# A change to a kernel

A Trainium2 kernel in Tile for eight cores. Each change is traced through the code before it is run; then its result is given, and at the end why.

## The inputs

From the reference program:

~~~python
D_MODEL = 2048
BATCH = 1
SEQ = 256
DEPTH = 2
CHUNK = 64
N_META = 16
D_FF = 4 * D_MODEL
MIX_WIDTH = D_MODEL
POOL_WIDTH = MIX_WIDTH // 2
POOL_WINDOWS = (2, 4, 8, 16)
POOL_GROUP = POOL_WIDTH // len(POOL_WINDOWS)
SSM_WIDTH = MIX_WIDTH - POOL_WIDTH
SSM_GROUP_CH = 16
SSM_GROUPS = SSM_WIDTH // SSM_GROUP_CH
SSM_STATE = 64
DT_MIN = 0.001
DT_MAX = 0.1
HEAD_DIM = 128
N_HEADS = D_MODEL // HEAD_DIM
N_KV_HEADS = 4
KV_GROUP = N_HEADS // N_KV_HEADS
IDX_HEADS = 16
IDX_DIM = 64
ROPE_THETA = 500000.0
ROPE_FRAC = 4
TOPK_MAX = 256
Q_BLOCK = 128
EPS = 1e-6
N_EVEN = (DEPTH + 1) // 2
N_ODD = DEPTH // 2
Q_W = N_HEADS * HEAD_DIM
KV_W = N_KV_HEADS * HEAD_DIM
IQ_W = IDX_HEADS * IDX_DIM
C_IN_WIDTH = Q_W + 2 * KV_W + IQ_W + IDX_DIM + IDX_HEADS
kernel_name = 'hybrid_pool_s5_dsa_block'
_drawn_inputs = setup_float32
def setup_float32(seed: int = 0) -> dict:
    key = jax.random.key(0)
    ks = jax.random.split(key, 24)
    f32 = jnp.float32
    def nrm(k, shape, s):
        return jax.random.normal(k, shape, f32) * s
    n_idx = jnp.arange(SSM_STATE, dtype=f32)
    return {
        'x': nrm(ks[0], (BATCH, SEQ, D_MODEL), 1.0),
        'meta': nrm(ks[1], (N_META, D_MODEL), 1.0),
        'norm_g': 1.0 + nrm(ks[2], (DEPTH, 4, D_MODEL), 0.02),
        'ab_w_in': nrm(ks[3], (N_EVEN, D_MODEL, MIX_WIDTH), D_MODEL ** -0.5),
        'pool_w': nrm(ks[4], (N_EVEN, len(POOL_WINDOWS), POOL_GROUP, POOL_GROUP), POOL_GROUP ** -0.5),
        'pool_scale': 1.0 + nrm(ks[5], (N_EVEN, POOL_WIDTH), 0.02),
        's5_lambda_re': -0.5 + nrm(ks[6], (N_EVEN, SSM_GROUPS, SSM_STATE), 0.01),
        's5_lambda_im': math.pi * n_idx + nrm(ks[7], (N_EVEN, SSM_GROUPS, SSM_STATE), 0.01),
        's5_log_dt': jax.random.uniform(ks[8], (N_EVEN, SSM_GROUPS), f32, math.log(DT_MIN), math.log(DT_MAX)),
        's5_b_re': nrm(ks[9], (N_EVEN, SSM_GROUPS, SSM_STATE, SSM_GROUP_CH), (2.0 * SSM_GROUP_CH) ** -0.5),
        's5_b_im': nrm(ks[10], (N_EVEN, SSM_GROUPS, SSM_STATE, SSM_GROUP_CH), (2.0 * SSM_GROUP_CH) ** -0.5),
        's5_c_re': nrm(ks[11], (N_EVEN, SSM_GROUPS, SSM_GROUP_CH, SSM_STATE), (2.0 * SSM_STATE) ** -0.5),
        's5_c_im': nrm(ks[12], (N_EVEN, SSM_GROUPS, SSM_GROUP_CH, SSM_STATE), (2.0 * SSM_STATE) ** -0.5),
        's5_d': nrm(ks[13], (N_EVEN, SSM_GROUPS, SSM_GROUP_CH), 1.0),
        's5_w_glu': nrm(ks[14], (N_EVEN, SSM_WIDTH, SSM_WIDTH), SSM_WIDTH ** -0.5),
        'ab_w_out': nrm(ks[15], (N_EVEN, MIX_WIDTH, D_MODEL), MIX_WIDTH ** -0.5),
        'c_w_in': nrm(ks[16], (N_ODD, D_MODEL, C_IN_WIDTH), D_MODEL ** -0.5),
        'c_w_out': nrm(ks[17], (N_ODD, Q_W, D_MODEL), Q_W ** -0.5),
        'mlp_w1': nrm(ks[18], (DEPTH, D_MODEL, D_FF), D_MODEL ** -0.5),
        'mlp_w2': nrm(ks[19], (DEPTH, D_FF, D_MODEL), D_FF ** -0.5),
    }
def setup_float32(seed=0):
    import zlib
    import numpy as np
    out = dict(_drawn_inputs(seed))
    spreads = {}
    factors = {}
    for name, (base, spread) in spreads.items():
        noise = np.random.default_rng([zlib.crc32(name.encode()), seed]).standard_normal(out[name].shape)
        drawn = base * np.exp(spread * noise) if base else spread * noise
        out[name] = __import__('jax').numpy.asarray(drawn.astype(out[name].dtype))
    for name, factor in factors.items():
        out[name] = (out[name] * factor).astype(out[name].dtype)
    return out
def setup_inputs():
    return {k: jnp.asarray(v).astype(jnp.bfloat16) for k, v in setup_float32(0).items()}
~~~

## The kernel

This version passes the check below. Parts that the changes do not touch are left out, as marked.

~~~python
import math
import numpy as np
import ml_dtypes
from concourse import mybir
import concourse.bass as bass
AF = mybir.ActivationFunctionType
OP = mybir.AluOpType
AX = mybir.AxisListType
bf = mybir.dt.bfloat16
hf = mybir.dt.float16
f32 = mybir.dt.float32
ALL = ("core_a", "core_b", "hbm")
G8 = [list(range(8))]
NB = ml_dtypes.bfloat16
T, TX, NM, KT = 272, 256, 16, 16
EPS = 1e-6
NC = 68
L = 4
def input_shard_spec():
    return {
        "x": (None, ALL, None),
        "meta": (ALL, None),
# ... lines 23 to 37 left out
def exch_pos():
    pos = []
    for h in range(2):
        for r in range(8):
            pos.append(2 * r + h)
            pos += [16 + 32 * r + 16 * h + j for j in range(16)]
    return np.array(pos)
def constants():
    pos = exch_pos()
    ident = np.eye(128, dtype=np.float32)
# ... lines 48 to 51 left out
    p64 = np.zeros((128, 128), np.float32)
# ... lines 53 to 57 left out
    for d in (128, 64):
# ... lines 59 to 66 left out
        tabs += [np.tile(c, (128 // d, 1)), np.tile(s, (128 // d, 1))]
    cb = np.concatenate([ident, p128, p64], axis=1).astype(NB)
    ct = np.concatenate(tabs, axis=1).astype(np.float16)
    idx = np.concatenate([np.arange(L + 1), L * np.arange(NC)]).astype(np.float32)
    cf = np.tile(idx[None, :], (128, 1)).astype(np.float32)
# ... lines 72 to 94 left out
def kernel(tc, ins, outs):
    from contextlib import ExitStack
    with ExitStack() as st:
        _kernel(tc, ins, outs, st)
def _kernel(tc, ins, outs, st):
    nc = tc.nc
    V, S, P, PE, SP = nc.vector, nc.scalar, nc.gpsimd, nc.tensor, nc.sync
# ... lines 102 to 107 left out
    def ps(dt=f32):
        cnt[0] += 1
        return pp.tile([128, 512 if dt == f32 else 1024], dt, name=f"ps{cnt[0]}", tag="ps")
    early = tc.sbuf_pool(name="early", bufs=1)
    cur = [early.__enter__()]
    def sb(shape, dt, name, tag=None):
        return cur[0].tile(shape, dt, name=name, tag=tag or name)
    def keep(shape, dt, name):
        return pool.tile(shape, dt, name=name)
    def mm(out, l, r, start, stop, **k):
        PE.matmul(out, l, r, start=start, stop=stop, **k)
    fz = pool.tile([128, 512], hf, name="fz")
    fbank = fp.tile([128, 512], f32, name="fbank")
    def fill(n):
        for _ in range(n):
            PE.matmul(fbank[:], fz[:, 0:128], fz[:], start=True, stop=True)
    tog = [0]
    def evac(out, in_):
        tog[0] += 1
        if tog[0] % 2:
            V.tensor_copy(out, in_)
        else:
            S.copy(out, in_)
# ... lines 131 to 150 left out
    SP.dma_start(out=xown[0:32, :], in_=ins["x"][0])
    SP.dma_start(out=xown[32:34, :], in_=ins["meta"][:, :])
    SP.dma_start(out=cf[:], in_=cf_d[:, :])
    S.dma_start(out=cb[:, 0:128], in_=cb_d[:, 0:128])
    lamraw = sb([8, 128], bf, "lamraw")
    S.dma_start(out=lamraw[0:4, :], in_=ins["s5_lambda_re"].rearrange("o (j e) n -> (o j) (e n)", e=2))
    S.dma_start(out=lamraw[4:8, :], in_=ins["s5_lambda_im"].rearrange("o (j e) n -> (o j) (e n)", e=2))
    S.dma_start(out=ngraw[:], in_=ins["norm_g"].rearrange("l i (k p) -> (l i k) p", p=128))
# ... lines 159 to 168 left out
        SP.dma_start(out=craw[:, ri, 0, :], in_=ins[c][0].rearrange("g c n -> (g c) n"))
    SP.dma_start(out=ws, in_=wiv[:, :, bass.ds(pid * 128 + 1024, 128)])
    dcol = sb([128, 1], bf, "dcol")
    SP.dma_start(out=dcol[:], in_=ins["s5_d"].rearrange("o g c -> (g c) o"))
    pscol = sb([128, 1], bf, "pscol")
    SP.dma_start(out=pscol[:], in_=ins["pool_scale"].rearrange("o c -> c o"))
# ... lines 175 to 178 left out
    def gate(ap):
        i = ngate[0]
        ngate[0] += 1
        w = 2 if ap.dtype == f32 else 1
        o = gate_t[0:1, 2 * i : 2 * i + w]
        SP.dma_start(out=o.bitcast(ap.dtype) if ap.dtype != hf else o, in_=ap)
    loads = []
    def pump(ap, n=1):
        if loads:
            gate(ap)
        for _ in range(n):
            if loads:
                loads.pop(0)()
    def add(out, in_):
        loads.append(lambda: SP.dma_start(out=out, in_=in_))
    def load_w1(l):
        v = ins["mlp_w1"][l].rearrange("(k p) c -> p k c", p=128)
        for q in range(8):
            add(w1t[:, 2 * q : 2 * q + 2, :], v[:, 2 * q : 2 * q + 2, :])
    def load_w2(l):
        v = ins["mlp_w2"][l].rearrange("(k p) c -> p k c", p=128)
        for q in range(8):
            add(w2t[:, q, :], v[:, q, :])
    ident = cb[:, 0:128]
    p128 = cb[:, 128:256]
    p64 = cb[:, 256:384]
    c128, s128, c64, s64 = (
        ctb[:, T * i : T * (i + 1)].rearrange("p (h r j) -> p h r j", h=2, r=8) for i in range(4)
    )
    ybuf = keep([128, 8, T], hf, "ybuf")
    rsb2 = keep([128, 2, 8, KT * 17], hf, "rsb2")
    rsb = [rsb2[:, h] for h in range(2)]
    agb2 = keep([128, 8, 2, KT * 17], hf, "agb2")
    agb = [agb2[:, :, h, :] for h in range(2)]
    rsc = [rsb2[:, h, :, 0 : KT * 16] for h in range(2)]
    rbuf2 = keep([128, 8, 2, 17], f32, "rbuf2")
    rbuf = [rbuf2[:, :, h, :] for h in range(2)]
    scb = keep([128, 2, T], f32, "scb")
    mbuf = keep([128, 2, T], bf, "mbuf")
    obuf = [agb2[:].bitcast(bf).rearrange("p a h b -> p (a h b)")[:, 2048 * h : 2048 * h + 2048] for h in range(2)]
    shared = [t[:] for t in [ybuf, rsb2, scb, mbuf, agb2, rbuf2]]
    cc = st.enter_context(tc.collective(replica_groups=G8, shared_outs=shared, sems=44))
    sem = iter(cc.sems)
    def a2a(out, in_, pat="R p S f -> S p R f"):
        s = next(sem)
        inc = cc.remote_dma_broadcast_einops(out, in_, remote_sem=s, rearrange=pat)
        cc.wait_inc(s, inc, acquire=[out])
    def gather(out, in_, pat="R p f -> S p R f"):
        s = next(sem)
        inc = cc.remote_dma_broadcast_einops(out, in_, remote_sem=s, repeat=pat)
        cc.wait_inc(s, inc, acquire=[out])
# ... lines 230 to 232 left out
    warm = keep([1, 4], f32, "warm")
# ... lines 234 to 267 left out
    gate(xs[0:1, 0, 0, 0:1])
    SP.dma_start(out=wp, in_=wiv[:, :, bass.ds((pid // 2) * 256, 256)])
    dl = sb([128, 2, 4], f32, "dl")
    V.tensor_tensor(dl[:], lam[:], dt[:].unsqueeze(1).to_broadcast([128, 2, 4]), op=OP.mult)
    NI = L + 1 + NC
    marg = sb([128, 4, L + 1], f32, "marg")
    V.tensor_tensor(
        marg[:],
        dl[:, 0, :].unsqueeze(2).to_broadcast([128, 4, L + 1]),
        cf[:, 0 : L + 1].unsqueeze(1).to_broadcast([128, 4, L + 1]),
        op=OP.mult,
    )
    mag = sb([128, 4, L + 1], f32, "mag")
    S.activation(mag[:], marg[:], AF.Exp)
    sqx = sb([128, 2, KT, 17], bf, "sqx")
    S.activation(sqx[:, :, :, 1:17], xx, AF.Square)
    S.activation(sqx[:, :, :, 0], xm, AF.Square)
    S.copy(craw[:, :, 1, :], craw[:, :, 0, :])
    dlp = sb([128, 4], f32, "dlp")
    V.tensor_scalar(dlp[:], dl[:, 1, :], 1.0 / (2 * math.pi), None, op0=OP.mult)
    ang = sb([128, 2, 4, NI], f32, "ang")
    V.tensor_tensor(
        ang[:, 1],
        dlp[:].unsqueeze(2).to_broadcast([128, 4, NI]),
        cf[:].unsqueeze(1).to_broadcast([128, 4, NI]),
        op=OP.mult,
    )
    V.tensor_scalar(ang[:, 0], ang[:, 1], 0.25, None, op0=OP.add)
    MAGIC = 1.5 * 2**23
    rnd = sb([128, 2, 4, NI], f32, "rnd")
    V.tensor_scalar(rnd[:], ang[:], MAGIC, MAGIC, op0=OP.add, op1=OP.subtract)
    V.tensor_tensor(ang[:], ang[:], rnd[:], op=OP.subtract)
    trig = sb([128, 2, 4, NI], f32, "trig")
    S.activation(trig[:], ang[:], AF.Sin, scale=6.283185)
    fill(3)
    xms = ps()
    for k in range(KT):
        mm(xms[:, 0:34], mean1[:], sqx[:, :, k, :], k == 0, k == KT - 1)
    xr = sb([128, 2, 17], f32, "xr")
    S.activation(xr[:].rearrange("p h j -> p (h j)"), xms[:, 0:34], AF.Sqrt, bias=epsc[:])
    cps = ps(bf)
    for ri in range(2):
        PE.transpose(cps[:, ri * 128 : ri * 128 + 128], craw[:, ri].rearrange("p d n -> p (d n)"), ident)
    tcnt = [0]
    def tt(a, b, op, shape=(128, 4), eng=None, dt_=f32):
        tcnt[0] += 1
        o = sb(list(shape), dt_, f"tt{tcnt[0]}")
        (eng or V).tensor_tensor(o[:], a, b, op=op)
        return o
    sq2 = tt(lam[:], lam[:], OP.mult, (128, 2, 4))
    den = tt(sq2[:, 0], sq2[:, 1], OP.add)
    V.reciprocal(den[:], den[:])
    lamd = tt(lam[:], den[:].unsqueeze(1).to_broadcast([128, 2, 4]), OP.mult, (128, 2, 4))
    pw2 = sb([128, 2, 4, L + 1], f32, "pw2")
    V.tensor_tensor(
        pw2[:], mag[:].unsqueeze(1).to_broadcast([128, 2, 4, L + 1]), trig[:, :, :, 0 : L + 1], op=OP.mult
    )
    pw_re, pw_im = pw2[:, 0], pw2[:, 1]
    z2 = sb([128, 2, 4], f32, "z2")
    V.tensor_scalar(z2[:, 0], pw2[:, 0, :, 1], 1.0, None, op0=OP.subtract)
    V.tensor_copy(z2[:, 1], pw2[:, 1, :, 1])
    fa = tt(z2[:], lamd[:, 0].unsqueeze(1).to_broadcast([128, 2, 4]), OP.mult, (128, 2, 4))
    fb = tt(z2[:], lamd[:, 1].unsqueeze(1).to_broadcast([128, 2, 4]), OP.mult, (128, 2, 4))
    fre = tt(fa[:, 0], fb[:, 1], OP.add)
    fim = tt(fa[:, 1], fb[:, 0], OP.subtract)
    V.reciprocal(xr[:], xr[:])
    gather(rbuf2[:].rearrange("p r h j -> p r (h j)"), xr[:].rearrange("p h j -> p (h j)"))
    B4 = (128, 2, 4, 16)
    bx = tt(braw[:], fre[:].unsqueeze(1).unsqueeze(3).to_broadcast(list(B4)), OP.mult, B4)
    by = tt(braw[:], fim[:].unsqueeze(1).unsqueeze(3).to_broadcast(list(B4)), OP.mult, B4)
    bre = tt(bx[:, 0], by[:, 1], OP.subtract, (128, 4, 16))
    bim = tt(bx[:, 1], by[:, 0], OP.add, (128, 4, 16))
    def powers(t, n):
        return t[:, :, 0:n].rearrange("p j k -> p k j").unsqueeze(3).to_broadcast([128, n, 4, 16])
    def over_k(t, n):
        return t.unsqueeze(1).to_broadcast([128, n, 4, 16])
    gate(xr[0:1, 0, 0:1])
    SP.dma_start(out=cb[:, 128:], in_=cb_d[:, 128:])
    SP.dma_start(out=ctb[:], in_=ct_d[:, :])
    SP.dma_start(out=pgt[:].rearrange("p a b -> p (a b)"), in_=pg_d[bass.ds((pid // 2) * 128, 128), :])
    SP.dma_start(out=pw, in_=ins["pool_w"][0, 0].rearrange("(k p) c -> p k c", p=128))
    SP.dma_start(out=wg, in_=ins["s5_w_glu"][0].rearrange("(k p) c -> p k c", p=128))
    for i in range(2):
        SP.dma_start(out=wo[:, i, :], in_=ins["ab_w_out"][0][bass.ds(pid * 128 + 1024 * i, 128), :])
    load_w1(0)
    load_w2(0)
    for _ in range(3):
        loads.pop(0)()
    dec = sb([128, 2, 4, NC], f32, "dec")
    for i in range(2):
        P.tensor_copy(dec[:, i], mag[:, :, L : L + 1].to_broadcast([128, 4, NC]))
    P.memset(dec[:, :, :, 0], 0.0)
    cn = sb([128, 2, 4, 16], f32, "cn")
    cpv = cps[:, 0:256].rearrange("p (i j e c) -> p i j e c", i=2, j=4, e=2)
    for e in range(2):
        r = slice(64 * e, 64 * e + 64)
        S.copy(cn[r, 0], cpv[r, 0, :, e, :])
        S.mul(cn[r, 1], cpv[r, 1, :, e, :], -1.0)
    S.activation(warm[:, 0:1], epsc[0:1, :], AF.Gelu_apprx_tanh)
    hres = keep([128, 2, KT, 17], f32, "hres")
    S.copy(hres[:, :, :, 1:17], xx)
# ... lines 369 to 374 left out
    for e in range(2):
        r = slice(64 * e, 64 * e + 64)
        P.tensor_tensor(caexp[r, 0, :, :, e, :], q1[r], q2[r], op=OP.add)
        P.tensor_tensor(caexp[r, 1, :, :, e, :], q3[r], q4[r], op=OP.subtract)
    W4 = (128, L, 4, 16)
# ... lines 380 to 383 left out
    for e in range(2):
        r = slice(64 * e, 64 * e + 64)
        V.tensor_tensor(wexp[r, 0, :, :, e, :], m1[r], m2[r], op=OP.subtract)
        V.tensor_tensor(wexp[r, 1, :, :, e, :], m3[r], m4[r], op=OP.add)
    cs16 = sb([128, 2, 4, NC], hf, "cs16")
    S.copy(cs16[:], trig[:, :, :, L + 1 :])
# ... lines 390 to 392 left out
    V.tensor_copy(pscf[:], pscol[:])
    av = [agb[h].rearrange("p r (k j) -> p r k j", k=KT) for h in range(2)]
    fill(8)
    ups = ps()
    for h in range(2):
        for k in range(KT):
            mm(ups[:, 136 * h : 136 * h + 136], ws[:, k, :], av[h][:, :, k, :], k == 0, k == KT - 1)
    wl = sb([128, 2, L, 128], hf, "wl")
    wps = ps(hf)
# ... lines 402 to 406 left out
    usf = us[:].rearrange("p c s -> p (c s)")
    def to_natural(dst, h):
        m_ = dst[:, 0:16].rearrange("p (r h) -> p h r", h=2)[:, h]
        x_ = dst[:, 16:T].rearrange("p (r h j) -> p h r j", r=8, h=2)[:, h]
        return m_, x_
    for h in range(2):
        m_, x_ = to_natural(usf, h)
        uv = ups[:, 136 * h : 136 * h + 136].rearrange("p (r j) -> p r j", r=8)
        V.tensor_tensor(m_, uv[:, :, 0], rbuf[h][:, :, 0], op=OP.mult)
        V.tensor_tensor(x_, uv[:, :, 1:17], rbuf[h][:, :, 1:17], op=OP.mult)
    V.tensor_copy(wl[:, 0].rearrange("p k m -> p (k m)"), wps[:, 0:512])
    S.copy(wl[:, 1].rearrange("p k m -> p (k m)"), wps[:, 512:1024])
# ... lines 419 to 421 left out
    for j in range(4):
        s_ = ps()
        sps.append(s_)
        for ri in range(2):
            for s in range(L):
                mm(
                    s_[:, ri * NC : (ri + 1) * NC],
                    wl[32 * j : 32 * j + 32, ri, L - 1 - s, :],
# ... lines 430 to 435 left out
    for j in range(4):
        for ri in range(2):
            mm(
                kps[32 * j : 32 * j + 32, 0 : L * 32],
                wexp[:, ri, 0, j].rearrange("p e c -> p (e c)"),
# ... lines 441 to 450 left out
    for c in range(2):
        tp = ps()
        ups2.append(tp)
        for h in range(2):
            for k in range(KT):
                mm(tp[:, 136 * h : 136 * h + 136], wp[:, k, c * 128 : c * 128 + 128], av[h][:, :, k, :], k == 0, k == KT - 1)
    wrot = sb([128, 2, 4, NC], f32, "wrot")
    for j in range(4):
        v = sps[j][:, 0 : 2 * NC].rearrange("p (i c) -> p i c", i=2)
        t1 = wk.tile([128, 2, NC], f32, name="t1")
        t2 = wk.tile([128, 2, NC], f32, name="t2")
        V.tensor_tensor(t1[:], v, cosr[:, j, :].unsqueeze(1).to_broadcast([128, 2, NC]), op=OP.mult)
        V.tensor_tensor(t2[:], v, sinr[:, j, :].unsqueeze(1).to_broadcast([128, 2, NC]), op=OP.mult)
        V.tensor_tensor(wrot[:, 0, j, :], t1[:, 0, :], t2[:, 1, :], op=OP.add)
        V.tensor_tensor(wrot[:, 1, j, :], t1[:, 1, :], t2[:, 0, :], op=OP.subtract)
    V.tensor_tensor_scan(
# ... lines 467 to 470 left out
        op0=OP.mult,
        op1=OP.add,
    )
    V.scalar_tensor_tensor(kl[:, 0, :], ident, dcf[:, 0:1], kl[:, 0, :], op0=OP.mult, op1=OP.add)
    hst = sb([128, 2, 4, NC], hf, "hst")
    u1 = sb([128, 2, 4, NC], hf, "u1")
    u2 = sb([128, 2, 4, NC], hf, "u2")
    V.tensor_tensor(u1[:], gsc[:], cs16[:, 0].unsqueeze(1).to_broadcast([128, 2, 4, NC]), op=OP.mult)
    V.tensor_tensor(u2[:], gsc[:], cs16[:, 1].unsqueeze(1).to_broadcast([128, 2, 4, NC]), op=OP.mult)
    V.tensor_tensor(hst[:, 0], u1[:, 0], u2[:, 1], op=OP.subtract)
    V.tensor_tensor(hst[:, 1], u1[:, 1], u2[:, 0], op=OP.add)
    yps = ps()
    yv = yps[:, 0:T].rearrange("p (c s) -> p c s", s=L)
    for lag in range(L):
        mm(yv[:, :, lag:L], kl[:, lag, :], us[:, :, 0 : L - lag], lag == 0, False, skip_group_check=True)
    for s in range(L):
        for j in range(4):
            for ri in range(2):
                mm(
                    yv[32 * j : 32 * j + 32, 1:NC, s],
                    caexp[:, ri, s + 1, j].rearrange("p e c -> p (e c)"),
# ... lines 492 to 498 left out
    for h in range(2):
        m_, x_ = to_natural(yps, h)
        S.activation(ysend[:, h, :, 0], m_, AF.Gelu_apprx_tanh)
        S.activation(ysend[:, h, :, 1:17], x_, AF.Gelu_apprx_tanh)
    gather(ybuf[:], ysend[:].rearrange("p h r j -> p (h r j)"))
    pump(ysend[0:1, 0, 0, 0:1], 4)
    for c in range(2):
        tp = ups2[c]
        for h in range(2):
            V.tensor_tensor(
                upT[:, c, h, :].rearrange("p (r j) -> p r j", r=8),
                tp[:, 136 * h : 136 * h + 136].rearrange("p (r j) -> p r j", r=8),
                rbuf[h],
                op=OP.mult,
            )
# ... lines 514 to 520 left out
    S.copy(utok[0:16, 2, :], tp[0:16, 512:768])
    fill(3)
    diff = sb([128, 2, T], hf, "diff")
    for c in range(2):
        tp = ps()
        cs = slice(c * 128, c * 128 + 128)
        mm(tp[:, 0:T], utok[:, 0, cs], pgt[:, 0, :], True, False)
        mm(tp[:, 0:T], utok[:, 1, cs], pgt[:, 1, :], False, False)
        mm(tp[:, 0:T], utok[0:16, 2, cs], pgt[0:16, 2, :], False, True)
        evac(diff[:, c, :], tp[:, 0:T])
    fill(3)
    tp = ps()
    for c in range(2):
        mm(tp[:, 0:T], pw[:, c, :], diff[:, c, :], c == 0, c == 1)
    ypool = sb([128, T], hf, "ypool")
    V.tensor_scalar(ypool[:], tp[:, 0:T], pscf[:, 0:1], None, op0=OP.mult)
    yhalf = sb([128, T], hf, "yhalf")
    V.tensor_scalar(yhalf[:], ysend[:].rearrange("p h r j -> p (h r j)"), 0.5, None, op0=OP.mult)
    fill(5)
    zps = ps()
    for r in range(8):
        mm(zps[:, 0:T], wg[:, r, :], ybuf[:, r, :], r == 0, r == 7)
    th = sb([128, T], hf, "th")
    S.activation(th[:], zps[:, 0:T], AF.Tanh, scale=0.5)
    yg = sb([128, T], hf, "yg")
    V.scalar_tensor_tensor(yg[:], th[:], 1.0, yhalf[:], op0=OP.add, op1=OP.mult)
    S.activation(warm[:, 1:2], epsc[0:1, :], AF.Sqrt)
    def run(main, *sides):
        sides = list(sides)
        n = 0
        for _ in main:
            n += 1
            for it in sides:
                if n >= it[0]:
                    next(it[1], None)
        for it in sides:
            for _ in it[1]:
                pass
    def groups(n, g):
        return [(i, min(g, n - i)) for i in range(0, n, g)]
    def project(h, nt, kts, lhs, rhs, recv, tag, pumps=(), cuts=(KT,)):
        n = 8 * nt
        c0 = 0
        send = wk.tile([128, 8, KT, nt], hf, name=f"send{tag}", tag="send")
        for m0, g in groups(KT, 512 // n):
            t_ = ps()
            for i in range(g):
                for k in range(kts):
                    mm(t_[:, i * n : (i + 1) * n], lhs(k, m0 + i), rhs(k), k == 0, k == kts - 1)
                if i < g - 1:
                    yield
# ... lines 572 to 575 left out
            if m0 in pumps:
                pump(send[0:1, 0, m0, 0:1], pumps[m0])
            if m0 + g in cuts:
                c1 = m0 + g
                a2a(recv[:, :, c0 * nt : c1 * nt], send[:, :, c0:c1, :].rearrange("p s m j -> p s (m j)"))
                c0 = c1
            yield
    last = [None]
    def gains(l, gi):
        return gT[:, l, gi, :].unsqueeze(2)
    def rsqrt(src, nt, tag):
        r_ = wk.tile([128, nt], f32, name=f"r{tag}", tag="r", bufs=4)
        S.activation(r_[:], src, AF.Sqrt, bias=epsc[:])
        V.reciprocal(r_[:], r_[:])
        return r_
    def residual(
        h, nt, recv, l, gi, res, hn, tag, nxt=None, out=None, rout=None, pads=2, lp=(0, 0), cuts=(KT,), gcuts=(KT,)
    ):
        S3 = [128, KT, nt]
        def parts(c):
            return [(a, b, [128, b - a, nt]) for a, b in zip((0,) + tuple(c), c)]
        if nxt:
            gg = wk.tile([128, KT], f32, name=f"gg{tag}", tag="gg")
            V.tensor_tensor(gg[:], gT[:, l, gi, :], gT[:, nxt[0], nxt[1], :], op=OP.mult)
            rg = wk.tile(S3, f32, name=f"rg{tag}", tag="rg")
            V.tensor_tensor(rg[:], res, gains(*nxt).to_broadcast(S3), op=OP.mult)
        yield
        mp = ps()
        mv = mp[:, 0 : KT * nt].rearrange("p (k j) -> p k j", k=KT)
        sq = wk.tile(S3, bf, name=f"sq{tag}", tag="sq")
        mg = wk.tile(S3, f32, name=f"mg{tag}", tag="mg")
        if nxt:
            mgg = wk.tile(S3, f32, name=f"mgg{tag}", tag="mgg")
        for a, b, sh in parts(cuts):
            for r in range(8):
                mm(mp[:, a * nt : b * nt], ident, recv[:, r, a * nt : b * nt], r == 0, r == 7)
            S.activation(sq[:, a:b], mv[:, a:b], AF.Square)
            if nxt:
                V.tensor_tensor(mgg[:, a:b], mv[:, a:b], gg[:, a:b].unsqueeze(2).to_broadcast(sh), op=OP.mult)
            if b < KT:
                V.tensor_tensor(mg[:, a:b], mv[:, a:b], gains(l, gi)[:, a:b].to_broadcast(sh), op=OP.mult)
                yield
        if lp[0]:
            pump(sq[0:1, 0, 0:1], lp[0])
        V.tensor_tensor(mg[:, a:b], mv[:, a:b], gains(l, gi)[:, a:b].to_broadcast(sh), op=OP.mult)
        yield
        t_ = ps()
        for k in range(KT):
            mm(t_[:, 0:nt], mean1[:], sq[:, k, :], k == 0, k == KT - 1)
        r_ = rsqrt(t_[:, 0:nt], nt, tag)
        if nxt:
            a_ = wk.tile(S3, hf, name=f"as{tag}", tag="as")
            for a, b, sh in parts(gcuts):
                V.tensor_tensor(mgg[:, a:b], mgg[:, a:b], r_[:].unsqueeze(1).to_broadcast(sh), op=OP.mult)
                V.tensor_tensor(a_[:, a:b], mgg[:, a:b], rg[:, a:b], op=OP.add)
                gather(out[:, :, a * nt : b * nt], a_[:, a:b].rearrange("p k j -> p (k j)"))
            yield
            gcuts = (KT,)
        for a, b, sh in parts(gcuts):
            V.tensor_tensor(mg[:, a:b], mg[:, a:b], r_[:].unsqueeze(1).to_broadcast(sh), op=OP.mult)
            V.tensor_tensor(hn[:, a:b], mg[:, a:b], res[:, a:b], op=OP.add)
        if nxt:
            sq = wk.tile(S3, bf, name=f"sr{tag}", tag="sq")
            S.activation(sq[:], hn, AF.Square)
        yield
        for _ in range(pads):
            yield
        if nxt:
            t_ = ps()
            for k in range(KT):
                mm(t_[:, 0:nt], mean1[:], sq[:, k, :], k == 0, k == KT - 1)
            r_ = rsqrt(t_[:, 0:nt], nt, tag + "r")
            gather(rout, r_[:])
            last[0] = r_[0:1, 0:1]
            yield
    def mlp_up(h, nt, src, rb, f_, tag, pumps=(), cuts=(0, KT)):
        n = 8 * nt
        v = src.rearrange("p r (k j) -> p r k j", k=KT)
        for m0, g in groups(8, 512 // n):
            t_ = ps()
            for a, b in zip(cuts, cuts[1:]) if m0 == 0 else [(0, KT)]:
                for i in range(g):
                    for k in range(a, b):
                        m = m0 + i
                        mm(
                            t_[:, i * n : (i + 1) * n],
                            w1t[:, k, m * 128 : m * 128 + 128],
                            v[:, :, k, :],
                            k == 0 and (i == 0 or m0 > 0 or len(cuts) == 2),
                            k == KT - 1,
                            skip_group_check=True,
                        )
                    if i < g - 1 and b == KT:
                        yield
            rl = wk.tile([128, g * n], hf, name=f"rl{tag}{m0}", tag="rl", bufs=3)
            S.activation(rl[:], t_[:, 0 : g * n], AF.Relu)
            rv = rl[:].rearrange("p (m r j) -> p m r j", m=g, r=8)
            V.tensor_tensor(rv, rv, rb.unsqueeze(1).to_broadcast([128, g, 8, nt]), op=OP.mult)
            V.tensor_tensor(f_[:, m0 : m0 + g, :].rearrange("p m n -> p (m n)"), rl[:], rl[:], op=OP.mult)
            if m0 in pumps:
                pump(f_[0:1, m0, 0:1], pumps[m0])
            yield
    def mlp_down(h, nt, f_, recv, tag, pumps=(), cuts=(KT,)):
        return project(
            h, nt, 8, lambda k, m: w2t[:, k, m * 128 : m * 128 + 128], lambda k: f_[:, k, :], recv, tag, pumps, cuts
        )
    def each(*gens):
        for g in gens:
            yield from g
    def drain(*gens):
        run(each(*gens))
    def chains(a, b):
        fill(5)
        next(a)
        next(a)
        fill(2)
        next(a)
        fill(2)
        next(b), next(a)
        fill(2)
        next(b), next(b)
        fill(3)
    def after_r(n):
        pump(last[0], n)
        yield
    w0 = []
    for h in range(2):
        hs = slice(136 * h, 136 * h + 136)
        srcs = (ypool, yg)
        w0.append(
            project(
                h, 17, 2, lambda k, m: wo[:, k, m * 128 : m * 128 + 128], lambda k, hs=hs: srcs[k][:, hs], rsb[h],
                f"a{h}", ({}, {15: 2})[h], ((9, KT), (KT,))[h],
            )
        )
    hs0 = [keep([128, KT, 17], f32, f"h0{h}") for h in range(2)]
    hs1 = [keep([128, KT, 17], f32, f"h1{h}") for h in range(2)]
    rs = [
        residual(h, 17, rsb[h], 0, 1, hres[:, h], hs0[h][:], f"b{h}", (0, 2), agb[h], rbuf[h], 0,
            cuts=((9, KT), (KT,))[h], gcuts=((8, KT), (KT,))[h]) for h in range(2)
    ]
    next(rs[0]), next(rs[1])
    drain(*w0)
    early.__exit__(None, None, None)
# ... lines 720 to 729 left out
    for ks in half_k:
        add(cqi[:, ks], cw[:, ks, bass.ds(pid * 128 + 3072, 128)])
    add(cki[:, :, 0, :], cw[:, :, 4096:4160])
    add(cwi[:], cw[:, :, 4160:4176])
    for i in range(2):
        for ks in half_k:
            add(ckv[:, ks, i, :], cw[:, ks, bass.ds((pid // 2) * 128 + 2048 + 512 * i, 128)])
    for ks in half_k:
        add(cq[:, ks], cw[:, ks, bass.ds(pid * 256, 256)])
    sel = sb([128, 2, 32], f32, "sel")
    add(sel[:].rearrange("p a b -> p (a b)"), sl_d[:, :])
    add(alt[:], al_d[bass.ds(pid * 32, 32), :])
    for k in range(2):
        add(cwo[:, k, :], ins["c_w_out"][0, k * 128 : k * 128 + 128, :])
    load_w1(1)
    load_w2(1)
    ff = [wk.tile([128, 8, 136], hf, name=f"f0{h}", tag="f") for h in range(2)]
    chains(*rs)
    run(
        each(*[mlp_up(h, 17, agb[h], rbuf[h], ff[h], f"e{h}", (), ((0, 8, KT), (0, KT))[h]) for h in range(2)]),
        (1, rs[0]),
        (2, each(rs[1], after_r(15))),
    )
    rs = [
        residual(h, 17, rsb[h], 0, 3, hs0[h][:], hs1[h][:], f"g{h}", (1, 0), agb[h], rbuf[h], 3, ((4, 0), (0, 0))[h]) for h in range(2)
    ]
    next(rs[0]), next(rs[1])
    drain(mlp_down(0, 17, ff[0], rsb[0], "f0"))
    V.tensor_copy(cki[:, :, 1, :], cki[:, :, 0, :])
    run(mlp_down(1, 17, ff[1], rsb[1], "f1"), (7, rs[0]))
    def proj(h, w, meta, t_=None):
        t_ = t_ or ps()
        lo = 0 if meta else 1
        n = 8 * (17 - lo)
        for k in range(KT):
            mm(t_[:, 0:n], w(k), av[h][:, :, k, lo:17], k == 0, k == KT - 1)
        return t_[:, 0:n].rearrange("p (r j) -> p r j", r=8)
    def rope(dst, src, perm, ct, st_, n, tag):
        t_ = ps()
        mm(t_[:, 0 : 8 * n], perm, src, True, True)
        a_ = wk.tile([128, 8, n], hf, name=f"ro{tag}", tag=f"ro{n}")
        b_ = wk.tile([128, 8, n], hf, name=f"rb{tag}", tag=f"rb{n}")
        V.tensor_tensor(a_[:], src, ct, op=OP.mult)
        V.tensor_tensor(b_[:], t_[:, 0 : 8 * n].rearrange("p (r j) -> p r j", r=8), st_, op=OP.mult)
        V.tensor_tensor(dst, a_[:], b_[:], op=OP.add)
    kiT = sb([128, 2, 8, 17], hf, "kiT")
    qiT = sb([128, 2, 8, 16], hf, "qiT")
    wi = sb([128, 2, 16], f32, "wi")
    qT = sb([128, 2, 2, 8, 16], hf, "qT")
    kT = sb([128, 2, 8, 17], hf, "kT")
    vT = sb([128, 2, 8, 17], hf, "vT")
    raw17 = lambda n_: wk.tile([128, 8, 17], hf, name=n_, tag="raw17", bufs=3)
    raw16 = lambda n_: wk.tile([128, 8, 16], hf, name=n_, tag="raw16", bufs=3)
    def indexer(h):
        t_ = proj(h, lambda k: cki[:, k].rearrange("p a b -> p (a b)"), True)
        xk = raw17(f"xki{h}")
        V.tensor_tensor(xk[:], t_, rbuf[h], op=OP.mult)
        yield
        t_ = proj(h, lambda k: cqi[:, k, :], False)
        xq = raw16(f"xqi{h}")
        S.copy(xq[:], t_)
        rope(kiT[:, h], xk[:], p64, c64[:, h], s64[:, h], 17, f"ki{h}")
        yield
        t_ = ps()
        for k in range(KT):
            mm(t_[0:16, 0:128], cwi[:, k, :], av[h][:, :, k, 1:17], k == 0, k == KT - 1)
        wt = wk.tile([16, 128], hf, name=f"wt{h}", tag="wt")
        S.copy(wt[:], t_[0:16, 0:128])
        rope(qiT[:, h], xq[:], p64, c64[:, h, :, 1:17], s64[:, h, :, 1:17], 16, f"qi{h}")
        if h == 1:
            relus(0)
        yield
        t_ = ps(hf)
        PE.transpose(t_[:, 0:16], wt[:], identh[0:16, 0:16])
        S.copy(wi[:, h, :], t_[:, 0:16])
        yield
    def keys(h):
        t_ = proj(h, lambda k: ckv[:, k, 0, :], True)
        x_ = raw17(f"xk{h}")
        V.tensor_tensor(x_[:], t_, rbuf[h], op=OP.mult)
        yield
        t_ = proj(h, lambda k: ckv[:, k, 1, :], True)
        V.tensor_tensor(vT[:, h], t_, rbuf[h], op=OP.mult)
        rope(kT[:, h], x_[:], p128, c128[:, h], s128[:, h], 17, f"k{h}")
        yield
    sc = 128 ** -0.5
    def queries(h):
        xs_ = []
        for e in range(2):
            t_ = proj(h, lambda k: cq[:, k, e * 128 : e * 128 + 128], False)
            x_ = raw16(f"xq{h}{e}")
            V.scalar_tensor_tensor(x_[:], t_, sc, rbuf[h][:, :, 1:17], op0=OP.mult, op1=OP.mult)
            xs_.append(x_)
            yield
        for e in range(2):
            rope(qT[:, e, h], xs_[e][:], p128, c128[:, h, :, 1:17], s128[:, h, :, 1:17], 16, f"q{h}{e}")
        yield
    wsel = sb([128, 2, 2], f32, "wsel")
    scs = sb([128, 2, T], f32, "scs")
    kif = kiT[:].rearrange("p h r j -> p (h r j)")
    rl = {}
    def relus(h):
        for e in (1, 0):
            t_ = ps()
            r = slice(64 * e, 64 * e + 64)
            mm(t_[:, 0:T], qiT[r, h].rearrange("p r j -> p (r j)"), kif[r, :], True, True, tile_position=(64 * e, 0))
            x_ = wk.tile([128, T], f32, name=f"sr{h}{e}", tag=f"sr{e}")
            if e:
                S.activation(x_[:], t_[:, 0:T], AF.Relu)
                rl[h, 1] = x_
            else:
                rl[h, 0] = (x_, t_)
    def heads(h):
        V.tensor_copy(wsel[:, h, :], wi[:, h, bass.ds(pv * 2, 2)])
    def scores(h):
        x_, t_ = rl[h, 0]
        V.tensor_scalar(x_[:], t_[:, 0:T], 0.0, wsel[:, h, 0:1], op0=OP.max, op1=OP.mult)
        V.scalar_tensor_tensor(
            scs[:, h, :], rl[h, 1][:], wsel[:, h, 1:2], x_[:], op0=OP.mult, op1=OP.add
        )
    run(each(indexer(0), keys(0), queries(0)), (2, each(rs[1], after_r(4))))
    heads(0)
    drain(indexer(1))
    heads(1)
    scores(0)
    relus(1)
    scores(1)
    a2a(scb[:].rearrange("p h f -> p (h f)"), scs[:].rearrange("p h f -> p (h f)"), "R (S p) f -> S (R p) f")
    pump(scs[0:1, 1, 0:1], 6)
    def best():
        t_ = ps()
        mm(t_[0:32, 0:T], ident32[0:32, 0:32], alt[:], True, False)
        fill(2)
        for h in range(2):
            mm(t_[0:32, 0:T], sel[:, h, :], scb[:, h, :], False, h == 1)
        work = sb([32, T], f32, "work")
        cur_ = t_[0:32, 0:T]
        for i in range(8):
            m8 = wk.tile([32, 8], f32, name="m8")
            V.max(m8[:], cur_)
            yield
            V.match_replace(work[:], m8[:], cur_, -3.0e38)
            cur_ = work[:]
            yield
        mask = sb([32, T], bf, "mask")
        V.tensor_scalar(mask[:], work[:], -2.0e38, -30000.0, op0=OP.is_gt, op1=OP.mult)
        for h in range(2):
            gather(mbuf[:, h, :], mask[16 * h : 16 * h + 16, :], "R p f -> S (R p) f")
        pump(mask[0:1, 0:1], 5)
        yield
    oT = [sb([128, 2, 128], hf, f"oT{h}") for h in range(2)]
    kf = kT[:].rearrange("p h r j -> p (h r j)")
    HE = [(h, e) for h in range(2) for e in range(2)]
    lg = {}
    def logits(h):
        for e in range(2):
            t_ = ps()
            lg[h, e] = t_
            mm(t_[:, 0:T], qT[:, e, h].rearrange("p r j -> p (r j)"), kf, True, False)
        yield
    def queries1():
        h = 1
        xs_ = []
        for e in range(2):
            t_ = proj(h, lambda k: cq[:, k, e * 128 : e * 128 + 128], False)
            x_ = raw16(f"xq{h}{e}")
            xs_.append((x_, t_))
        ct, st_ = c128[:, h, :, 1:17], s128[:, h, :, 1:17]
        for x_, t_ in xs_:
            V.scalar_tensor_tensor(x_[:], t_, sc, rbuf[h][:, :, 1:17], op0=OP.mult, op1=OP.mult)
            yield
        ab = []
        for e in range(2):
            fill(6 - 5 * e)
            t_ = ps()
            mm(t_[:, 0:128], p128, xs_[e][0][:], True, True)
            a_ = wk.tile([128, 8, 16], hf, name=f"ro1{e}", tag="ro16")
            b_ = wk.tile([128, 8, 16], hf, name=f"rb1{e}", tag="rb16")
            ab.append((a_, b_))
            V.tensor_tensor(a_[:], xs_[e][0][:], ct, op=OP.mult)
            yield
            V.tensor_tensor(b_[:], t_[:, 0:128].rearrange("p (r j) -> p r j", r=8), st_, op=OP.mult)
            yield
        for e in range(2):
            V.tensor_tensor(qT[:, e, h], ab[e][0][:], ab[e][1][:], op=OP.add)
            yield
    h2 = [keep([128, KT, 16], f32, f"h2{h}") for h in range(2)]
    rf16 = [rbuf[h][:, :, 0:16] for h in range(2)]
    rs2 = [
        residual(
            h, 16, rsc[h], 1, 1, hs1[h][:, :, 1:17], h2[h][:], f"l{h}", (1, 2), agb[h][:, :, 0:256],
            rf16[h], 0, cuts=((8, KT), (KT,))[h], gcuts=((8, KT), (KT,))[h],
        )
        for h in range(2)
    ]
    drain(keys(1))
    next(rs2[0]), next(rs2[1])
    vtok = sb([68, 4, 128], hf, "vtok")
    bs = best()
    next(bs), next(bs)
    vps = ps(hf)
    vf = vT[:].rearrange("p h r j -> p (h r j)")
    for i in range(4):
        PE.transpose(vps[0:68, i * 128 : i * 128 + 128], vf[:, i * 68 : i * 68 + 68], identh[:])
    S.copy(vtok[:].rearrange("p i d -> p (i d)"), vps[0:68, 0:512])
    q1 = queries1()
    for _ in range(3):
        next(bs), next(bs)
    run(bs, (1, q1))
    drain(logits(0))
    fill(7)
    drain(logits(1))
    fill(4)
    for h, e in HE:
        mm(lg[h, e][:, 0:T], ident, mbuf[:, h, :], False, True)
    fill(6)
    prs, nms, sms = {}, {}, {}
    for h, e in HE:
        nm = wk.tile([128, 1], f32, name=f"nm{h}{e}", tag="nm", bufs=4)
        V.tensor_reduce(nm[:], lg[h, e][:, 0:T], axis=AX.X, op=OP.max, negate=True)
        pr = wk.tile([128, T], hf, name=f"pr{h}{e}", tag="pr", bufs=4)
        sm = wk.tile([128, 1], f32, name=f"sm{h}{e}", tag="sm", bufs=4)
        S.activation(pr[:], lg[h, e][:, 0:T], AF.Exp, bias=nm[:], accum_out=sm[:])
        prs[h, e], sms[h, e] = pr, sm
    for h, e in HE:
        V.reciprocal(sms[h, e][:], sms[h, e][:])
        V.tensor_scalar(prs[h, e][:], prs[h, e][:], sms[h, e][:], None, op0=OP.mult)
    pts = {}
    for h, e in HE:
        tp = ps(hf)
        for i in range(4):
            PE.transpose(tp[0:68, i * 128 : i * 128 + 128], prs[h, e][:, i * 68 : i * 68 + 68], identh[:])
        pts[h, e] = (tp, wk.tile([68, 4, 128], hf, name=f"pt{h}{e}", tag="pt", bufs=4))
    def weighted(h):
        for e in range(2):
            tp, pt = pts[h, e]
            (V.tensor_copy, S.copy)[e](pt[:].rearrange("p i d -> p (i d)"), tp[0:68, 0:512])
        for e in range(2):
            t_ = ps()
            for i in range(4):
                mm(t_[:, 0:128], vtok[:, i, :], pts[h, e][1][:, i, :], i == 0, i == 3)
            (V.tensor_copy, S.copy)[e](oT[h][:, e, :], t_[:, 0:128])
        yield
    def c_out(h):
        return project(h, 16, 2, lambda k, m: cwo[:, k, m * 128 : m * 128 + 128], lambda k: oT[h][:, k, :], rsc[h], f"k{h}", (), ((8, KT), (KT,))[h])
    drain(weighted(0))
    rs = rs2
    run(c_out(0), (3, weighted(1)))
    drain(c_out(1))
    S.activation(warm[:, 2:3], prs[1, 1][0:1, 0:1], AF.Sqrt)
    ff = [wk.tile([128, 8, 128], hf, name=f"f1{h}", tag="f") for h in range(2)]
    chains(*rs)
    run(
        each(*[mlp_up(h, 16, agb[h][:, :, 0:256], rf16[h], ff[h], f"o{h}", (), ((0, 8, KT), (0, KT))[h]) for h in range(2)]),
        (1, rs[0]),
        (2, each(rs[1], after_r(99))),
    )
    def finish(h):
        hb = wk.tile([128, KT, 16], bf, name=f"hb{h}", tag="hb")
        yield from residual(
            h, 16, rsc[h], 1, 3, h2[h][:], hb[:], f"q{h}", pads=(3, 0)[h], cuts=((KT,), (8, KT))[h],
            gcuts=((KT,), (8, KT))[h],
        )
        ot = wk.tile([16, 2048], bf, name=f"ot{h}", tag="send")
        ov = outs[0][0].rearrange("(r h j) f -> h r j f", r=8, h=2)[h]
        for q in range(4):
            t_ = ps(bf)
            for k in range(4):
                PE.transpose(t_[0:16, k * 128 : k * 128 + 128], hb[:, q * 4 + k, :], ident)
            evac(ot[:, q * 512 : (q + 1) * 512], t_[0:16, 0:512])
            if q % 2:
                c = slice(1024 * (q // 2), 1024 * (q // 2) + 1024)
                gather(obuf[h][:, c], ot[:, c], "R p f -> S (R p) f")
                SP.dma_start(out=ov[:, :, c], in_=obuf[h][:, c])
        yield
    fin = [finish(h) for h in range(2)]
    next(fin[0]), next(fin[1])
    drain(mlp_down(0, 16, ff[0], rsc[0], "p0"))
    run(mlp_down(1, 16, ff[1], rsc[1], "p1", (), (8, KT)), (7, fin[0]))
    fill(8)
    next(fin[1])
    fill(2)
    next(fin[1])
    fill(2)
    next(fin[1])
    fill(6)
    drain(fin[1])
    assert not loads
~~~

## The check

Each version is built for the chip and then run in the instruction-level simulator with its race detector on. The run must end, and the outputs must be finite and agree with the reference within bounds. A version can fail by a data race, a semaphore race, a deadlock, NaN or inf, wrong values, a read of memory that it has not written, or a refusal by the build. The simulator fills memory that was never written with NaN and refuses most reads of bytes that still belong to an earlier tile. Tile gives a tile its slot at its first write; tiles of one tag take their slots in the order in which the code first writes them, while other ready work may be reordered; a deadlock over slots is found when the kernel is built. The race detector takes semaphore waits and drains, with what follows from them, as order. Queue order serves between TensorE's matmuls and transposes, except in the row-tile case below; on another engine it does not order a compute instruction's write after an earlier compute instruction's read, whatever the distance. It also counts as data races, when nothing orders them, two engines on one PSUM bank and 32-partition quadrant, reads included; two matmuls from different row tiles of one tiling mode into one bank and quadrant; and two Pool instructions in which different Q7 cores both read or both write the same 16 partitions, the cores being counted from each operand's start partition. A wait on an engine's compute instruction covers its earlier compute instructions. Most reads of SBUF or PSUM bytes last written under another tensor's name are refused, padding included.

## Change 1, to the kernel above

~~~diff
--- before.py
+++ after.py
@@ -600,24 +600,24 @@
             rg = wk.tile(S3, f32, name=f"rg{tag}", tag="rg")
             V.tensor_tensor(rg[:], res, gains(*nxt).to_broadcast(S3), op=OP.mult)
         yield
-        mp = ps()
-        mv = mp[:, 0 : KT * nt].rearrange("p (k j) -> p k j", k=KT)
         sq = wk.tile(S3, bf, name=f"sq{tag}", tag="sq")
         mg = wk.tile(S3, f32, name=f"mg{tag}", tag="mg")
         if nxt:
             mgg = wk.tile(S3, f32, name=f"mgg{tag}", tag="mgg")
+        if lp[0]:
+            pump(recv[0:1, 0, 0:1], lp[0])
         for a, b, sh in parts(cuts):
+            mp = ps()
+            mv = mp[:, 0 : (b - a) * nt].rearrange("p (k j) -> p k j", j=nt)
             for r in range(8):
-                mm(mp[:, a * nt : b * nt], ident, recv[:, r, a * nt : b * nt], r == 0, r == 7)
-            S.activation(sq[:, a:b], mv[:, a:b], AF.Square)
+                mm(mp[:, 0 : (b - a) * nt], ident, recv[:, r, a * nt : b * nt], r == 0, r == 7)
+            S.activation(sq[:, a:b], mv, AF.Square)
             if nxt:
-                V.tensor_tensor(mgg[:, a:b], mv[:, a:b], gg[:, a:b].unsqueeze(2).to_broadcast(sh), op=OP.mult)
+                V.tensor_tensor(mgg[:, a:b], mv, gg[:, a:b].unsqueeze(2).to_broadcast(sh), op=OP.mult)
             if b < KT:
-                V.tensor_tensor(mg[:, a:b], mv[:, a:b], gains(l, gi)[:, a:b].to_broadcast(sh), op=OP.mult)
+                V.tensor_tensor(mg[:, a:b], mv, gains(l, gi)[:, a:b].to_broadcast(sh), op=OP.mult)
                 yield
-        if lp[0]:
-            pump(sq[0:1, 0, 0:1], lp[0])
-        V.tensor_tensor(mg[:, a:b], mv[:, a:b], gains(l, gi)[:, a:b].to_broadcast(sh), op=OP.mult)
+        V.tensor_tensor(mg[:, a:b], mv, gains(l, gi)[:, a:b].to_broadcast(sh), op=OP.mult)
         yield
         t_ = ps()
         for k in range(KT):
@@ -685,8 +685,8 @@
     def drain(*gens):
         run(each(*gens))
     def chains(a, b):
-        fill(5)
         next(a)
+        fill(1)
         next(a)
         fill(2)
         next(a)
@@ -748,15 +748,15 @@
     run(
         each(*[mlp_up(h, 17, agb[h], rbuf[h], ff[h], f"e{h}", (), ((0, 8, KT), (0, KT))[h]) for h in range(2)]),
         (1, rs[0]),
-        (2, each(rs[1], after_r(15))),
+        (3, each(rs[1], after_r(15))),
     )
     rs = [
-        residual(h, 17, rsb[h], 0, 3, hs0[h][:], hs1[h][:], f"g{h}", (1, 0), agb[h], rbuf[h], 3, ((4, 0), (0, 0))[h]) for h in range(2)
+        residual(h, 17, rsb[h], 0, 3, hs0[h][:], hs1[h][:], f"g{h}", (1, 0), agb[h], rbuf[h], 3, ((2, 0), (0, 0))[h]) for h in range(2)
     ]
     next(rs[0]), next(rs[1])
     drain(mlp_down(0, 17, ff[0], rsb[0], "f0"))
     V.tensor_copy(cki[:, :, 1, :], cki[:, :, 0, :])
-    run(mlp_down(1, 17, ff[1], rsb[1], "f1"), (7, rs[0]))
+    run(mlp_down(1, 17, ff[1], rsb[1], "f1"), (6, rs[0]))
     def proj(h, w, meta, t_=None):
         t_ = t_ or ps()
         lo = 0 if meta else 1
@@ -764,12 +764,14 @@
         for k in range(KT):
             mm(t_[:, 0:n], w(k), av[h][:, :, k, lo:17], k == 0, k == KT - 1)
         return t_[:, 0:n].rearrange("p (r j) -> p r j", r=8)
-    def rope(dst, src, perm, ct, st_, n, tag):
+    def rope(dst, src, perm, ct, st_, n, tag, mid=None):
         t_ = ps()
         mm(t_[:, 0 : 8 * n], perm, src, True, True)
         a_ = wk.tile([128, 8, n], hf, name=f"ro{tag}", tag=f"ro{n}")
         b_ = wk.tile([128, 8, n], hf, name=f"rb{tag}", tag=f"rb{n}")
         V.tensor_tensor(a_[:], src, ct, op=OP.mult)
+        if mid:
+            mid()
         V.tensor_tensor(b_[:], t_[:, 0 : 8 * n].rearrange("p (r j) -> p r j", r=8), st_, op=OP.mult)
         V.tensor_tensor(dst, a_[:], b_[:], op=OP.add)
     kiT = sb([128, 2, 8, 17], hf, "kiT")
@@ -795,9 +797,12 @@
             mm(t_[0:16, 0:128], cwi[:, k, :], av[h][:, :, k, 1:17], k == 0, k == KT - 1)
         wt = wk.tile([16, 128], hf, name=f"wt{h}", tag="wt")
         S.copy(wt[:], t_[0:16, 0:128])
-        rope(qiT[:, h], xq[:], p64, c64[:, h, :, 1:17], s64[:, h, :, 1:17], 16, f"qi{h}")
         if h == 1:
             relus(0)
+        rope(
+            qiT[:, h], xq[:], p64, c64[:, h, :, 1:17], s64[:, h, :, 1:17], 16, f"qi{h}",
+            (lambda: first_head(0)) if h else None,
+        )
         yield
         t_ = ps(hf)
         PE.transpose(t_[:, 0:16], wt[:], identh[0:16, 0:16])
@@ -841,18 +846,20 @@
                 rl[h, 0] = (x_, t_)
     def heads(h):
         V.tensor_copy(wsel[:, h, :], wi[:, h, bass.ds(pv * 2, 2)])
-    def scores(h):
+    def first_head(h):
         x_, t_ = rl[h, 0]
         V.tensor_scalar(x_[:], t_[:, 0:T], 0.0, wsel[:, h, 0:1], op0=OP.max, op1=OP.mult)
+    def scores(h):
         V.scalar_tensor_tensor(
-            scs[:, h, :], rl[h, 1][:], wsel[:, h, 1:2], x_[:], op0=OP.mult, op1=OP.add
+            scs[:, h, :], rl[h, 1][:], wsel[:, h, 1:2], rl[h, 0][0][:], op0=OP.mult, op1=OP.add
         )
     run(each(indexer(0), keys(0), queries(0)), (2, each(rs[1], after_r(4))))
     heads(0)
     drain(indexer(1))
+    relus(1)
+    scores(0)
     heads(1)
-    scores(0)
-    relus(1)
+    first_head(1)
     scores(1)
     a2a(scb[:].rearrange("p h f -> p (h f)"), scs[:].rearrange("p h f -> p (h f)"), "R (S p) f -> S (R p) f")
     pump(scs[0:1, 1, 0:1], 6)
@@ -875,7 +882,7 @@
         V.tensor_scalar(mask[:], work[:], -2.0e38, -30000.0, op0=OP.is_gt, op1=OP.mult)
         for h in range(2):
             gather(mbuf[:, h, :], mask[16 * h : 16 * h + 16, :], "R p f -> S (R p) f")
-        pump(mask[0:1, 0:1], 5)
+        pump(mask[0:1, 0:1], 4)
         yield
     oT = [sb([128, 2, 128], hf, f"oT{h}") for h in range(2)]
     kf = kT[:].rearrange("p h r j -> p (h r j)")
@@ -933,7 +940,7 @@
         PE.transpose(vps[0:68, i * 128 : i * 128 + 128], vf[:, i * 68 : i * 68 + 68], identh[:])
     S.copy(vtok[:].rearrange("p i d -> p (i d)"), vps[0:68, 0:512])
     q1 = queries1()
-    for _ in range(3):
+    for _ in range(2):
         next(bs), next(bs)
     run(bs, (1, q1))
     drain(logits(0))
@@ -975,14 +982,14 @@
     drain(weighted(0))
     rs = rs2
     run(c_out(0), (3, weighted(1)))
+    S.activation(warm[:, 2:3], prs[1, 1][0:1, 0:1], AF.Sqrt)
     drain(c_out(1))
-    S.activation(warm[:, 2:3], prs[1, 1][0:1, 0:1], AF.Sqrt)
     ff = [wk.tile([128, 8, 128], hf, name=f"f1{h}", tag="f") for h in range(2)]
     chains(*rs)
     run(
         each(*[mlp_up(h, 16, agb[h][:, :, 0:256], rf16[h], ff[h], f"o{h}", (), ((0, 8, KT), (0, KT))[h]) for h in range(2)]),
         (1, rs[0]),
-        (2, each(rs[1], after_r(99))),
+        (3, each(rs[1], after_r(99))),
     )
     def finish(h):
         hb = wk.tile([128, KT, 16], bf, name=f"hb{h}", tag="hb")
@@ -1000,15 +1007,18 @@
             if q % 2:
                 c = slice(1024 * (q // 2), 1024 * (q // 2) + 1024)
                 gather(obuf[h][:, c], ot[:, c], "R p f -> S (R p) f")
-                SP.dma_start(out=ov[:, :, c], in_=obuf[h][:, c])
+                if h:
+                    SP.dma_start(out=ov[:, :, c], in_=obuf[h][:, c])
+                else:
+                    loads.append(lambda c=c: SP.dma_start(out=ov[:, :, c], in_=obuf[h][:, c]))
         yield
     fin = [finish(h) for h in range(2)]
     next(fin[0]), next(fin[1])
     drain(mlp_down(0, 16, ff[0], rsc[0], "p0"))
-    run(mlp_down(1, 16, ff[1], rsc[1], "p1", (), (8, KT)), (7, fin[0]))
-    fill(8)
+    assert not loads
+    run(mlp_down(1, 16, ff[1], rsc[1], "p1", {12: 2}, (8, KT)), (7, fin[0]))
     next(fin[1])
-    fill(2)
+    fill(9)
     next(fin[1])
     fill(2)
     next(fin[1])
~~~

### Trace

1. Hunks in order.
- `residual`: one `ps()` tile per part instead of one for all parts; the pump moves ahead of the matmuls, and its gate reads `recv[0:1, 0, 0:1]` instead of `sq`.
- `chains`: `fill(5)` goes, `fill(1)` comes after the first step.
- First `mlp_up` run: `rs[1]` starts at 3 instead of 2. g0 pumps 2 loads instead of 4. f1's side starts at 6.
- `rope` gains `mid`; `relus(0)` moves before the last rope of `indexer(1)`; `scores` is split into `first_head` and `scores`; `relus(1)` and `scores(0)` precede `heads(1)`.
- Mask pump 4 instead of 5; two pre-steps of `best` instead of three; the warm Sqrt moves before `drain(c_out(1))`; the second `mlp_up` run starts its side at 3.
- `finish(0)` queues its output DMAs in `loads`; `mlp_down(1, 16, ...)` pumps `{12: 2}`; fills change.

2. Per-part `mp`. For b0, cuts are (9, 16) and nt = 17. Part 0: `mp[:, 0:153]`, viewed as [128, 9, 17]. Part 1: `mp[:, 0:119]`, [128, 7, 17], from `recv[:, r, 153:272]`. `sq[:, a:b]`, `mgg[:, a:b]` and `gg[:, a:b]` match both. After the loop, `a, b, sh, mv` are those of the last part, so the final `mg` is [128, 7, 17] from the second tile. With cuts (16,), mv is [128, 16, 17], 272 fp32, inside one bank. For l0 and q1, (8, 16) with nt = 16 gives 128 columns twice. Every column of `mg`, `mgg` and `sq` is written once. Each part has its own `first_mm` in its own bank.

3. Does the extra PSUM tile risk a slot cycle? Part 0's tile is read by `S.activation`, the `mgg` product if any, and the `mg` product, all written before the `yield`. None of these reads needs a later PSUM tile, so part 0's slot frees without help from part 1. The open `mlp_up` tile across the side steps is as it was. No cycle.

4. The moved pump. Only g0 passes `lp[0]`, with `recv = rsb[0]`. The gate operand is fp16, shape [1, 1], so `o` is used unbitcast with w = 1; that is legal. Those bytes come from f0's `a2a`, whose `wait_inc(s, inc, acquire=[out])` is written in `mlp_down(0, ...)`, drained before `rs[0]` reaches its second step. The read has its writer.

5. Does that DMA read meet a later remote write? `rsb2` is in `shared_outs`, and peers next write `rsb[0]` through `rsc[0]` in `c_out(0)`. The PE reads feed `sq`, then a gather that peers need; the gate DMA writes only `gate_t`, which nothing printed reads. So the data chain alone does not order it. What remains is the collective's own hand-off: the read is an ordinary traced access to a declared shared tensor, and Tile's collectives send ready signals for which the peers wait. A k0 write into this buffer should therefore wait until its local accessors are finished. The printed lines do not show that signal being built, so some risk stays here.

6. Load counts. Before the adds: 16 for w1 and w2, less 3, 4 and 2, leaves 7. The adds, taking `half_k` as two slices (its definition is left out), are cqi 2, cki 1, cwi 1, ckv 4, cq 2, sel 1, alt 1, cwo 2, w1 8, w2 8 = 30. `after_r(15)` takes 7 w2 plus cqi, cki, cwi, ckv, leaving 22. g0 takes the two cq loads, before `queries(0)`. `after_r(4)` takes sel, alt and both cwo, before `best` and `c_out`. scs takes 6 of w1; mask takes the last 2 of w1 and 2 of w2, before the `mlp_up` that reads w1t. `after_r(99)` takes the last 6 of w2, before `mlp_down(0, 16, ...)`. Every consumer follows its load in the code, and the new `assert not loads` holds.

7. Side starts at 3. In the first `mlp_up` run, h = 0 multiplies by `rbuf[0]` at the end of group 0. `rs[0]` writes that gather at n = 1, before it. h = 1 begins after n = 8 (groups of 3, 3, 2); `rs[1]` writes `rbuf[1]` at n = 3. In the second run h = 0 takes 8 yields as well. Both gathers precede their readers. In `chains`, the number and order of `next` calls is unchanged.

8. Indexer. In `indexer(1)`'s third stage `relus(0)` reads `qiT[r, 0]`, written in `indexer(0)`, and all of `kif`, whose h = 1 half was written in the stage before. It needs no `qiT[:, 1]`, so standing before that rope is right. `mid` runs `first_head(0)`: `rl[0, 0]` has just been set, and `wsel[:, 0, 0:1]` was written by `heads(0)` before the drain. The lambda is passed only when h = 1. `first_head` is bound before the drain runs.

9. After the drain: `relus(1)` reads `qiT[r, 1]`, now written. `scores(0)` reads `rl[0, 1]` and x from `first_head(0)`. `heads(1)` reads `wi[:, 1]`, written in the last stage of `indexer(1)`; then `first_head(1)`, `scores(1)`. Could tag `sr1` deadlock, since sr11 is first written before `scores(0)` reads sr01? Even with one slot, the ScalarE write waits for `scores(0)` on VectorE, which needs only sr01 and sr00. sr10 is first written in `first_head(1)`, after `scores(0)`. No cycle. The two row tiles go to separate PSUM tiles, as before.

10. Softmax part. `best` has 17 yields; 2 + 4 are used, 11 remain, and q1 with 8 yields ends in the run or its drain before `logits(1)`. `qT[:, :, 1]` is written in time. The warm Sqrt reads `prs[1, 1]`, whose tag has 4 slots and 4 tiles, so it is still live.

11. Output. `mlp_down(1, 16, ...)` has groups m0 = 0, 4, 8, 12 and 16 yields. `fin[0]` has passed its first yield; n = 7 gives the second, 8 the third, 9 to 11 the pads, 12 the output body, which appends two lambdas. The pump at m0 = 12 runs between yields 15 and 16, so `loads` holds exactly 2; the gate reads the local `send`, and both DMAs are issued. The last `assert not loads` holds. `c=c` binds the slice; h and `ov` belong to that generator.

12. Is `obuf[0]` intact when read later? It is elements 0 to 2047 of `agb2`; `finish(1)` writes 2048 to 4095. Both gathers into `obuf[0]` come before the deferred DMAs in the code. If SP stalls there, it waits on gathers issued earlier on every core, so no circle forms. One extra gate is used (11 printed calls against 10); `gate_t`'s width is left out, so nothing can be concluded from it.

13. `fin[1]`: three `next` calls remain, matching part 0, part 1 and the hn stage; `drain` does the rest. The fills write only `fbank`.

14. Weighing. Shapes, load counts, tile order and deferred outputs all close. The riskiest new access is the SP gate's read of shared `rsb[0]`; its data side closes with `acquire=[out]`, its reuse side with the ready signals. Forecast: the version should pass; a data race at that gate would be the likeliest failure.

Verdict before the run: it passes the check (chance of passing: 75 in 100).

### Result

The version failed with a data race.

~~~text
concourse.bass_interp.WorkerRaceCondition: Worker process crashed during simulation: 2 (exit code 1), 3 (exit code 1), 4 (exit code 1), 5 (exit code 1), 6 (exit code 1), 7 (exit code 1), 8 (exit code 1)
Worker 2 raised bass_rust.RaceCondition: Multi-core race on rsb2_149: prior op issued by core 1, current op issued by core 0 (detected on core 1)
WRITE(rsb2_149) without proper synchronization with prior op READ(rsb2_149) that updates DMAHW1_88 to 112, but this WRITE only waited on DMAHW1_88 >= 96. The prior op is SDMA packets on HWDGE queue of SP (qSPDynamicHW) engines 0 (#45 on engine 0).
Prior Instruction I-1446 :  SP DMACopy wait:S[DMAHW1_88]>=96 out=[dt.float16@gate_t_147_set+10:[[128, 1], [1, 1]]] in=[dt.float16@rsb2_149_set:[[4352, 1], [1, 1]]] queue=qSPDynamicHW mode=Copy oob_is_err=True cce_op=AluOpType.bypass single_packet=False ant_dge_precooked=False  update:S[DMAHW1_88]+=16 layer=timed_kernel
Current Instruction I-2248 :  PL RemoteDMABroadcastHostgenTriggerAnt wait:S[Activation_88]>=83 out=[dt.float16@rsb2_149_set:[[4352, 128], [272, 8], [1, 128]]] in=[dt.float16@sendk0_2213_set:[[2048, 128], [256, 8], [1, 128]]] contiguous_bytes=256 remote_sem=121 remote_sem_name=collective_20_88 local_sem_update=SyncUpdate(sync_type='semaphore', id=166, ant_name='DMAHOSTGEN1_88', update_mode='sem-add-imm', update_value=16, update_reg=None) src_stride_d=512 src_stride_i=262144 src_stride_j=0 dst_stride_s=544 dst_stride_i=262144 dst_stride_j=0 dim_i=128 dim_j=1 dst_shared=False cce=0 cce_dtype=0 re [cut]
Prior Instruction Traceback:
File "kernel.py", line 98, in kernel
_kernel(tc, ins, outs, st)
File "kernel.py", line 759, in _kernel
run(mlp_down(1, 17, ff[1], rsb[1], "f1"), (6, rs[0]))
File "kernel.py", line 555, in run
next(it[1], None)
File "kernel.py", line 608, in residual
pump(recv[0:1, 0, 0:1], lp[0])
~~~

## Trying a fix

The message names I-1446, core 1's gate DMA of `pump(recv[0:1, 0, 0:1], lp[0])`: it reads `rsb2` and raises `DMAHW1_88` to 112. I-2248, core 0's broadcast of `sendk0`, writes those bytes, ordered only behind `DMAHW1_88 >= 96`, the count before that DMA; its line is cut. Step 5 saw that no data chain orders this read, but trusted ready signals. The PE reads of `recv` lead through `sq` to what each core sends before peers reach `c_out(0)`. The gate fills only `gate_t`, whose DMA nothing printed waits for. Moving the gate onto `recv` set this off. A repair can give the gate a local operand that still follows the arrival of `rsb[0]`; `sq` is the first one. The other printed gates read tensors outside `shared`.

~~~diff
--- before.py
+++ after.py
@@ -605,6 +605,4 @@
         if nxt:
             mgg = wk.tile(S3, f32, name=f"mgg{tag}", tag="mgg")
-        if lp[0]:
-            pump(recv[0:1, 0, 0:1], lp[0])
         for a, b, sh in parts(cuts):
             mp = ps()
@@ -618,4 +616,6 @@
                 V.tensor_tensor(mg[:, a:b], mv, gains(l, gi)[:, a:b].to_broadcast(sh), op=OP.mult)
                 yield
+        if lp[0]:
+            pump(sq[0:1, 0, 0:1], lp[0])
         V.tensor_tensor(mg[:, a:b], mv, gains(l, gi)[:, a:b].to_broadcast(sh), op=OP.mult)
         yield
~~~

The gate now reads local `sq`, so no peer writes its source, and Tile orders the slot's reuse inside the core. Only g0 passes `lp[0]`, and its single part fills `sq` before the pump. Both cq loads stay in the same generator step, so load counts and the 11 gates are unchanged; `gate_t` already built at that number. The remaining risk is a fault that the early race hid, in the reordered scores or the deferred outputs. Chance of passing: 83 in 100.

The patched version passed the check.

The run confirms that the shared read was the fault and that the rest of change 1 passes with it gone; the patched version was not run on a chip. The patch cures the fault: the gate DMA reads a tile that no peer writes. It gives up the early pump, since the two cq loads again wait for the matmuls over `recv` and the Square. No other printed gate needs mending. For the gate on `xs`, whose definition is left out, that rests on the passing run and not on printed lines.

## Why change 1 failed

The deciding rule is in the message: a peer's write must follow the completion of every earlier local read of those bytes, the gate DMA's included. `wait_inc` orders this core's later accesses to `acquire=[out]`. Before the change the gate read the local `sq`, which no peer writes.

On a chip only the checker objects: the two bytes land in `gate_t`, which no printed line reads, so either value serves.

The trace in hindsight. Step 5 went wrong. It found the pair, `rsb[0]` read by the gate and `rsc[0]` written by `c_out(0)`, and noted that "the data chain alone does not order it". It then assumed that a ready signal makes the peers wait for an "ordinary traced access to a declared shared tensor". No printed line shows such a signal waiting for this SP DMA, and the run showed that the order given left the read out.

The SP reads of a shared buffer that the passing kernel prints, into `ov`, come at the end with no later remote write to the same bytes. So its printed lines offered no precedent for this read.

Step 14 repeated the assumption in "its reuse side with the ready signals", though it named the right race as likeliest. Step 12 left the width of `gate_t` open; the failing version was built with the extra gate, and the patched version passed with it.

To carry over. When a change moves a DMA gate's source from a local tile to a shared collective buffer, find the wait that carries that DMA's completion to the peers before their next write into those bytes.
